# Two-layer conditioned hybrid block with attention, pooling and spatial gating branches

A Trainium2 kernel in Tile, and a series of changes to it. Each change is traced through the code, then its result is given.

The kernel streams weight pieces through SP DMAs into `raw`, `sb` or `u6` tiles. `run_items` walks the list of items: it loads ahead, splits most weights into F32R high and low halves on ACT and DVE, and runs the PE products, three per pair of halves in `three`. Longer chains, namely K and Q normalisation, attention, pooling and spatial gating, are Python generators in `side`, advanced by `step_side` between items or finished by `drain`. Work postponed by a set number of items sits in `later`, and attention postpones its transposes and value products in `pend`. Tile orders the engines by the tiles that they share and gives each tile a slot of its tag, with 20 slots for `u6`, 6 for `s2` and 8 PSUM banks.

## The inputs

The reference program's inputs, by name, type and shape:

~~~text
x_prompt: float32 [1, 128, 2048]
x_sample: float32 [1, 256, 2048]
cache_k: float32 [1, 2, 128, 2, 128]
cache_v: float32 [1, 2, 128, 2, 128]
c: float32 [1, 2048]
c_ctx: float32 [2048]
norm_w: float32 [2, 2048]
w_ada: float32 [2, 2048, 6144]
b_ada: float32 [2, 6144]
w_in: float32 [2, 2048, 5120]
q_norm_w: float32 [2, 128]
k_norm_w: float32 [2, 128]
sgu_norm_w: float32 [2, 512]
w_sgu: float32 [2, 4, 128, 128]
b_sgu: float32 [2, 4, 128]
w_pool: float32 [2, 4, 128, 128]
pool_scale: float32 [2, 512]
w_br_a: float32 [2, 1024, 2048]
w_br_b: float32 [2, 512, 2048]
w_br_c: float32 [2, 512, 2048]
w_merge: float32 [2, 2048, 6144]
b_merge: float32 [2, 6144]
w_out: float32 [2, 2048, 2048]
final_norm_w: float32 [2048]
~~~

## The kernel

This version passes the check below. Parts that the changes do not touch are left out, as marked.

~~~python
from contextlib import ExitStack
import concourse.bass as bass
import concourse.tile as tile
from concourse import mybir
from concourse.masks import make_identity
from concourse._compat import with_exitstack
F32 = mybir.dt.float32
F32R = mybir.dt.float32r
I32 = mybir.dt.int32
AF = mybir.ActivationFunctionType
ALU = mybir.AluOpType
AX = mybir.AxisListType
P = 128
D = 2048
KC = D // P
T = 384
EPS = 1e-6
SC = 128 ** -0.5
DEPTH = 2
C_Q, C_K, C_GA, C_U, C_VB, C_GB, C_Z, C_GC = 0, 1024, 1536, 2560, 3072, 3584, 4096, 4608
ZW = 408
N_STREAM = 674
GROUPS = ((0, 0, 128), (1, 128, 384))
@with_exitstack
def hybrid_kernel(ctx: ExitStack, tc: tile.TileContext, x_t, cond_t, cond, vecs_t, cache_kt, cache_v, w_stream,
                  q_norm_w, k_norm_w, sgu_pool_t, b_sgu, rope_tab, edge_tab, y_t, state_k, state_v, order):
    nc = tc.nc
    PE, ACT, DVE, POOL, SP = nc.tensor, nc.scalar, nc.vector, nc.gpsimd, nc.sync
    ctx.enter_context(tc.manual_schedule())
    const = ctx.enter_context(tc.tile_pool(name="const", bufs=1))
    lay = ctx.enter_context(tc.tile_pool(name="lay", bufs=2))
    wraw = ctx.enter_context(tc.tile_pool(name="wraw", bufs=6))
    wsplit = ctx.enter_context(tc.tile_pool(name="wsplit", bufs=3))
    big = ctx.enter_context(tc.tile_pool(name="big", bufs=20))
    mid = ctx.enter_context(tc.tile_pool(name="mid", bufs=6))
    sbp = ctx.enter_context(tc.tile_pool(name="sbp", bufs=4))
    small = ctx.enter_context(tc.tile_pool(name="small", bufs=16))
    psum = ctx.enter_context(tc.tile_pool(name="psum", bufs=8, space=bass.MemoryType.PSUM))
    uid = [0]
    def nm(s):
        uid[0] += 1
        return f"{s}_{uid[0]}"
    def unit(dt=F32, shape=(P, 4, T)):
        return big.tile(list(shape), dt, tag="u6", name=nm("u"))
    def s2(shape=(P, 512)):
        return mid.tile(list(shape), F32, tag="s2", name=nm("s"))
    def sm(n):
        return small.tile([P, 16], F32, tag="sm", name=nm("m"))[:, :n]
    def bank():
        return psum.tile([P, 512], F32, tag="b", name=nm("b"))
    def rsqrt_from_sum(ss, n, width, out, scratch):
        v, a = scratch
        DVE.tensor_scalar(v, ss, 1.0 / n, EPS, ALU.mult, ALU.add)
        DVE.tensor_scalar(a.bitcast(I32), v.bitcast(I32), 1, None, ALU.logical_shift_right)
        DVE.tensor_scalar(out.bitcast(I32), a.bitcast(I32), -1.0, float(0x5F3759DF), ALU.mult, ALU.add)
        for _ in range(3):
            DVE.tensor_tensor(a, out, out, ALU.mult)
            DVE.scalar_tensor_tensor(a, a, -0.5, v, ALU.mult, ALU.mult)
            DVE.scalar_tensor_tensor(out, a, 1.5, out, ALU.add, ALU.mult)
    def split_to(dst_h, dst_l, src):
        ACT.activation(dst_h, src, AF.Copy)
        DVE.tensor_tensor(dst_l, src, dst_h.bitcast(F32), ALU.subtract)
    ident = const.tile([P, P], F32, name="ident")
    make_identity(nc, ident[:])
    ones = const.tile([P, P], F32, name="ones")
    POOL.memset(ones[:], 1.0)
    eps = const.tile([P, 1], F32, name="eps")
    POOL.memset(eps[:], EPS)
    sel = const.tile([P, 2], F32, name="sel")
    DVE.tensor_reduce(sel[:], ident.rearrange("p (c r) -> p r c", r=32)[:, 0:2, :], axis=AX.X, op=ALU.add)
    scT = const.tile([P, KC, 32], F32, name="scT")
    DVE.memset(scT[:], 0.0)
    edge = const.tile([P, 4, 4, 8], F32, name="edge")
    rope = const.tile([P, 2, 2, P], F32, name="rope")
    cols = []
    def load_vectors():
        raw = s2((P, 128))
        SP.dma_start(raw[:, 0:32], cond_t)
        cl = const.tile([P, 2, P], F32, name="cols")
# ... lines 80 to 88 left out
        def vec_load():
            SP.dma_start(cl[:], vecs_t)
        def halve():
            for c in cols:
                DVE.tensor_scalar(c["merge"], c["merge"], 0.5, None, ALU.mult)
# ... lines 94 to 96 left out
    mods = [const.tile([P, 48, 2], F32, name=f"mods{l}") for l in range(DEPTH)]
    part = const.tile([P, 48, 2], F32, name="part")
    sB = {}
    scrap = const.tile([P, 1024], mybir.dt.bfloat16, name="scrap")
    def spread_cond():
        def chunk(g, q):
            sl = sB[g, q // 2][:, (q % 2) * 512:(q % 2 + 1) * 512]
            sg = s2()
            ACT.activation(sg[:], sl, AF.Tanh, scale=0.5)
            DVE.tensor_scalar(sg[:], sg[:], 0.5, 0.5, ALU.mult, ALU.add)
            DVE.tensor_tensor(sl, sl, sg[:], ALU.mult)
        return [lambda g=g, q=q: chunk(g, q) for q in range(4) for g in range(2)]
    def load_cond():
        for g in range(2):
            for hf in range(2):
                sB[g, hf] = sbp.tile([P, 1024], F32, tag="sb", name=nm("sb"))
                POOL.dma_start(sB[g, hf][:], cond[g, hf * 1024:(hf + 1) * 1024].partition_broadcast(P))
    xt_dram = [x_t, tc.dram_tile([4, P, 4, T], F32, name="xt")]
    items = []
    later = {}
    side = []
    pos = [0]
    def after(fn, delay=1):
        later.setdefault(pos[0] + delay, []).append(fn)
    def step_side():
        while side:
            try:
                next(side[0])
                return
            except StopIteration:
                side.pop(0)
    def drain(gen):
        for _ in gen:
            pass
        if gen in side:
            side.remove(gen)
    class Item:
        def __init__(self, srcs, mm=None, pre=None, post=None, split=True, before=None, wide=False):
            self.srcs, self.mm, self.pre, self.post, self.split = srcs, mm, pre, post, split
            self.before, self.wide, self.ready = before, wide, None
            self.width, self.H, self.early = 1024, None, False
    loaded = [0]
    lowq = []
    midq = []
    have = set()
    def midpoint():
        while midq:
            midq.pop(0)()
    held = {"sb": 0, "u": 0, "raw": 0}
    def load_upto(n, first=False):
        while loaded[0] < min(n, len(items)):
            it = items[loaded[0]]
            if it.wide:
                kind = "sb" if first and held["sb"] < 4 else "u"
            else:
                kind = "raw"
            if first and held[kind] >= {"sb": 4, "u": 9, "raw": 6}[kind]:
                return
            held[kind] += 1
            it.kind = kind
            loaded[0] += 1
            if kind == "sb":
                it.raw = sbp.tile([P, 1024], F32, tag="sb", name=nm("sb"))
            elif kind == "u":
                it.raw = unit(shape=(P, 1024))
            else:
                it.raw = wraw.tile([P, 1024], F32, tag="raw", name=nm("raw"))
            n_col = it.srcs[-1][1]
            SP.dma_start(it.raw[:, :n_col], w_stream[len(order), :, :n_col])
            order.append(it.srcs)
    def do_split(it, near=True):
        ready = not it.ready or it.ready()
        if it.pre and ready and not it.early:
            it.pre(it)
        if it.split and not it.H and (ready or (it.early and near)):
            it.H = wsplit.tile([P, 1024], F32R, tag="H", name=nm("H"))
            it.L = wsplit.tile([P, 1024], F32R, tag="L", name=nm("L"))
            if loaded[0] and it is items[6]:
                DVE.tensor_copy(it.H[:, :it.width], it.raw[:, :it.width])
                DVE.tensor_tensor(it.L[:, :it.width], it.raw[:, :it.width], it.H[:, :it.width].bitcast(F32),
                                  ALU.subtract)
            else:
                split_to(it.H[:, :it.width], it.L[:, :it.width], it.raw[:, :it.width])
        if it.pre and ready and it.early:
            it.pre(it)
        return ready and (not it.split or it.H is not None)
    def run_items(n_wide, wide_ahead, ahead=5, ahead_split=2):
        n = len(items)
        for i, it in enumerate(items):
            it.idx = i
        sp, inflight = 0, 0
        for i in range(n):
            while lowq and lowq[0][0].idx < i:
                lowq.pop(0)[1]()
            if i < n_wide:
                load_upto(min(i + 1 + wide_ahead, n_wide + ahead), True)
            else:
                load_upto(i + 1 + ahead)
            pos[0] = i
            it = items[i]
            inflight -= it.split
            if i + 1 < n_wide and items[i + 1].early:
                def ahead_of(j=i + 1):
                    nonlocal sp, inflight
                    if sp == j and j < loaded[0] and do_split(items[j]):
                        inflight += 1
                        sp += 1
                midq.append(ahead_of)
            while sp < n and (sp <= i or i >= n_wide and inflight + items[sp].split <= ahead_split) and sp < loaded[0]:
                if not do_split(items[sp], sp <= i + 1):
                    assert sp > i
                    break
                inflight += items[sp].split
                sp += 1
            if it.before:
                it.before()
            if it.mm:
                it.mm(it)
            midpoint()
            held[it.kind] -= 1
            if it.post:
                it.post()
            while i < n_wide and sp <= i + 2 and sp < loaded[0] and inflight + items[sp].split <= ahead_split:
                if not do_split(items[sp], sp <= i + 1):
                    break
                inflight += items[sp].split
                sp += 1
            if i < 6:
                idle = bank()
                for _ in range(3):
                    PE.matmul(idle[:, 0:P], ones[:], ident[:], start=True, stop=True)
                midpoint()
            for fn in later.pop(i, []):
                fn()
            step_side()
            if it.split and lowq:
                lowq.pop(0)[1]()
        i = n
        while later:
            pos[0] = i
            for fn in later.pop(i, []):
                fn()
            i += 1
    def three(ps, lh, ll, rh, rl, first, last):
        PE.matmul(ps, lh, rh, start=first, stop=False)
        PE.matmul(ps, lh, rl, start=False, stop=False)
        PE.matmul(ps, ll, rh, start=False, stop=last)
    def hslice(u, kk, t):
        return u[kk // 4][:, kk % 4, t * P:(t + 1) * P]
    def tok_strip(w, col, h, post, sizes=(2,) * 8):
        st = {}
        def mk(k0, nk):
            def mm(it):
                if k0 == 0:
                    st["ps"] = [bank() for _ in range(3)]
                for k in range(nk):
                    if k:
                        midpoint()
                    kk = k0 + k
                    cs = slice(k * 512, (k + 1) * 512)
                    if it.early:
                        for q, (a, b) in enumerate(((0, it.H), (0, it.L), (1, it.H))):
                            for t in range(3):
                                PE.matmul(st["ps"][t][:], hslice(h[a], kk, t), b[:, cs], start=(kk == 0 and q == 0),
                                          stop=(kk == 15 and q == 2))
                        continue
                    for t in range(3):
                        three(st["ps"][t][:], hslice(h[0], kk, t), hslice(h[1], kk, t), it.H[:, cs], it.L[:, cs],
                              kk == 0, kk == 15)
            return mm
        out, k0 = [], 0
        for nk in sizes:
            it = Item([(0, 512 * nk, w, k0, nk, col, 512)], mk(k0, nk),
                      post=(lambda: post(st["ps"])) if k0 + nk == 16 else None)
            it.width = 512 * nk
            it.chunks = list(range(k0, k0 + nk))
            out.append(it)
            k0 += nk
        return out
    def t_strip(w, col, act, K, post, before=None, i0=0):
        st = {}
        n_p = K // 512
        def mk(i):
            def mm(it):
                if i == i0:
                    st["ps"] = [bank() for _ in range(2)]
# ... lines 283 to 298 left out
    def ada_strip(l, c0, n=4, late=0):
# ... lines 300 to 302 left out
        def mk(i):
            def mm(it):
                if i == 0:
                    st["ps"] = bank()
                for k in range(nk):
                    kk = nk * i + k
                    cg = kk % 4
                    PE.matmul(st["ps"][32 * cg:32 * cg + 32, :w], scT[:, kk, :], it.raw[:, k * w:(k + 1) * w],
                              start=(kk < 4), stop=(kk >= 12))
            return mm
        def post():
            e = s2()
            ACT.activation(e[:, :w], st["ps"][:, :w], AF.Copy)
            def fin():
                pc = bank()
                m = mods[l][:, c0:c0 + n, :]
                src = m
                if n == 1:
                    PE.matmul(pc[:, 0:2], e[:, 0:P], sel[:], start=True, stop=True)
                    src = pc[:, 0:2].rearrange("p (k r) -> p k r", r=2)
                else:
                    for j in range(n):
                        PE.transpose(pc[:, j * P:(j + 1) * P], e[:, j * P:(j + 1) * P], ident[:])
                    DVE.tensor_reduce(m, pc[:, 0:w].rearrange("p (k c r) -> p k r c", c=4, r=32)[:, :, 0:2, :],
                                      axis=AX.X, op=ALU.add)
                DVE.tensor_tensor(m, src, cols[l]["ada"][:, c0:c0 + n].unsqueeze(2).to_broadcast([P, n, 2]), ALU.add)
                have.update((l, k) for k in range(c0, c0 + n))
                if c0 >= 32:
                    DVE.tensor_scalar(m, m, 0.25, None, ALU.mult)
                if 16 <= c0 < 32:
                    DVE.scalar_tensor_tensor(
                        m, m, 1.0, cols[l]["norm"][:, c0 - 16:c0 - 16 + n].unsqueeze(2).to_broadcast([P, n, 2]),
                        ALU.add, ALU.mult)
            midq.append(fin)
# ... lines 337 to 342 left out
            def pre(it):
                for g in range(2):
                    lowq.append((it, lambda g=g: step(it, g)))
# ... lines 346 to 361 left out
    def mix(base, extra, every, skip=0):
        out = []
        ex = list(extra)
        for j, b in enumerate(base):
            out.append(b)
            if j >= skip and (j - skip) % every == every - 1 and ex:
                out.append(ex.pop(0))
        return out, ex
    def token_sums(part):
        ps = bank()
        for t in range(3):
            PE.matmul(ps[:, 2 * t:2 * t + 2], part[:, t * P:(t + 1) * P], ones[:, 0:2], start=True, stop=True)
        return ps[:, 0:6]
    def mean_of(acc):
        v = sm(6)
        DVE.tensor_scalar(v, token_sums(acc), 1.0 / D, EPS, ALU.mult, ALU.add)
        return v
    def rstd_of(v0, last):
        v, y, a = sm(6), sm(6), sm(6)
        DVE.scalar_tensor_tensor(v, token_sums(last), 1.0 / D, v0, ALU.mult, ALU.add)
        ACT.activation(y, v, AF.Sqrt)
        DVE.reciprocal(y, y)
        DVE.tensor_tensor(a, y, y, ALU.mult)
        DVE.scalar_tensor_tensor(a, a, -0.5, v, ALU.mult, ALU.mult)
        DVE.scalar_tensor_tensor(y, a, 1.5, y, ALU.add, ALU.mult)
        return y
    def spread_rstd(rs):
        pr = bank()
        for t in range(3):
            PE.matmul(pr[:, t * P:(t + 1) * P], rs[:, 2 * t:2 * t + 1].to_broadcast([P, P]), ident[:],
                      start=True, stop=True)
        return pr
    def h_chunks(l, kks, xT, rb, h):
        ts = []
        for kk in kks:
            if rb is None:
                ts.append(xT[kk // 4][:, kk % 4, :])
                continue
            t = s2()
            pr = state.pop("pr", None) if kk == 1 else state.get("pr")
            DVE.tensor_tensor(t[:, :T], xT[kk // 4][:, kk % 4, :], (rb if pr is None else pr)[:, :T], ALU.mult)
            ts.append(t)
            if kk == 1:
                DVE.tensor_copy(rb[:, :T], pr[:, :T])
        for kk, t in zip(kks, ts):
            f = s2()
            dh, dl = h[0][kk // 4][:, kk % 4, :], h[1][kk // 4][:, kk % 4, :]
            for g, lo, hi in GROUPS:
                sh, a = mods[l][:, kk, g:g + 1], mods[l][:, 16 + kk, g:g + 1]
                ACT.activation(dh[:, lo:hi], t[:, lo:hi], AF.Identity, bias=sh, scale=a)
                DVE.tensor_scalar(f[:, lo:hi], t[:, lo:hi], a, sh, ALU.mult, ALU.add)
            DVE.tensor_tensor(dl, f[:, :T], dh.bitcast(F32), ALU.subtract)
    def transpose_heads(raw, nh, dst):
        for hd in range(nh):
            ps = bank()
            for t in range(3):
                PE.transpose(ps[:, t * P:(t + 1) * P], raw[:, t, hd * P:(hd + 1) * P], ident[:])
            ACT.activation(dst(hd), ps[:, :T], AF.Copy)
            yield
    def qk_task(l, raw, nh, w_src, dst, is_k):
        wb = s2((P, 128))
        POOL.dma_start(wb[:, :P], w_src.partition_broadcast(P))
        sq = unit(shape=(P, 3, nh * P))
        ACT.activation(sq[:], raw[:], AF.Square)
        ss, rs = sm(12), sm(12)
        n = 3 * nh
        DVE.tensor_reduce(ss[:, :n], sq.rearrange("p t (h d) -> p (t h) d", d=P), axis=AX.X, op=ALU.add)
        yield
        rsqrt_from_sum(ss[:, :n], 128, n, rs[:, :n], (sm(12)[:, :n], sm(12)[:, :n]))
        if not is_k:
            DVE.tensor_scalar(rs[:, :n], rs[:, :n], SC, None, ALU.mult)
        rv = raw.rearrange("p t (h d) -> p (t h) d", d=P)
        yield
        for i in range(n):
            ACT.activation(rv[:, i, :], rv[:, i, :], AF.Copy, scale=rs[:, i:i + 1])
            if i % 4 == 3:
                yield
        DVE.tensor_tensor(rv, rv, wb[:, :P].unsqueeze(1).to_broadcast([P, n, P]), ALU.mult)
        if is_k:
            POOL.dma_start(state_k[0, l].rearrange("s h d -> s (h d)"), raw[:, 0, :])
        yield
        for t in range(2):
            r4 = raw[:, 1 + t, :].rearrange("p (h b f e) -> p h b f e", b=2, f=2, e=32)
            q4 = sq[:, 1 + t, :].rearrange("p (h b f e) -> p h b f e", b=2, f=2, e=32)
            for b in range(2):
                sn = rope[:, t, 1, b * 64:(b + 1) * 64].rearrange("p (f e) -> p f e", f=2)
                DVE.tensor_tensor(q4[:, :, b], r4[:, :, b, ::-1, :], sn.unsqueeze(1).to_broadcast([P, nh, 2, 32]),
                                  ALU.mult)
            yield
        for t in range(2):
            rt = raw[:, 1 + t, :].rearrange("p (h d) -> p h d", d=P)
            DVE.tensor_tensor(rt, rt, rope[:, t, 0, :].unsqueeze(1).to_broadcast([P, nh, P]), ALU.mult)
        yield
        DVE.tensor_tensor(raw[:, 1:3, :], raw[:, 1:3, :], sq[:, 1:3, :], ALU.add)
        yield
        yield
        yield
        yield from transpose_heads(raw, nh, dst)
    def kv_task(l, raw, kT, v_sb):
        SP.dma_start(kT[:, :, T:512], cache_kt[l])
        SP.dma_start(v_sb[:, 3, :], cache_v[0, l].rearrange("s h d -> s (h d)"))
        if l == 0:
            SP.dma_start(rope[:], rope_tab)
            SP.dma_start(edge[:], edge_tab)
        POOL.dma_start(state_v[0, l].rearrange("s h d -> s (h d)"), v_sb[:, 0, :])
        yield from qk_task(l, raw, 2, k_norm_w[l], lambda hd: kT[:, hd, 0:T], True)
    def attn_task(g, qT, kT, v_sb, out):
        pend = []
        def tick(n):
            while pend and len(pend) > n:
                pend.pop(0)()
        for t in range(3):
            k0, nk, vt = ((0, 128, (0,)), (128, 384, (1, 2, 3)), (128, 384, (1, 2, 3)))[t]
            pT = unit(shape=(P, 3, 512))
            for hd in range(4):
                tick(1)
                ps = bank()
                PE.matmul(ps[:, :nk], qT[:, hd, t * P:(t + 1) * P], kT[:, g, k0:k0 + nk], start=True, stop=True)
                nmx, sums = sm(1), sm(1)
                DVE.tensor_reduce(nmx, ps[:, :nk], axis=AX.X, op=ALU.max, negate=True)
                pr = s2()
                ACT.activation(pr[:, :nk], ps[:, :nk], AF.Exp, bias=nmx, accum_out=sums)
                DVE.reciprocal(sums, sums)
                ACT.activation(pr[:, :nk], pr[:, :nk], AF.Copy, scale=sums)
                def tr(pr=pr, hd=hd, pT=pT, nk=nk):
                    p2 = bank()
                    for kt in range(nk // P):
                        PE.transpose(p2[:, kt * P:(kt + 1) * P], pr[:, kt * P:(kt + 1) * P], ident[:])
                    ACT.activation(pT[:, 0:nk // P, hd * P:(hd + 1) * P],
                                   p2[:, :nk].rearrange("p (k q) -> p k q", q=P), AF.Copy)
                pend.append(tr)
                yield
            def pv(t=t, vt=vt, pT=pT):
                po = bank()
                for i, v in enumerate(vt):
                    PE.matmul(po[:], v_sb[:, v, g * P:(g + 1) * P], pT[:, i, :], start=(i == 0),
                              stop=(i == len(vt) - 1))
                ACT.activation(out[:, :, t * P:(t + 1) * P], po.rearrange("p (h q) -> p h q", q=P), AF.Copy)
            pend.append(pv)
            tick(2)
            yield
        while pend:
            tick(len(pend) - 1)
            yield
    state = {}
    def load_x():
        xT = [unit() for _ in range(4)]
        for u in range(4):
            for q in range(2):
                SP.dma_start(xT[u][:, 2 * q:2 * q + 2, :], x_t[u, :, 2 * q:2 * q + 2, :])
        return xT
    def sum_x(xT):
        ps = bank()
        for u in range(4):
            for q in range(2):
                sq = unit(shape=(P, 2, T))
                ACT.activation(sq[:], xT[u][:, 2 * q:2 * q + 2, :], AF.Square)
                DVE.tensor_tensor(sq[:, 0, :], sq[:, 0, :], sq[:, 1, :], ALU.add)
                PE.matmul(ps[:, :T], ones[:], sq[:, 0, :], start=(u + q == 0), stop=(u + q == 4))
        y, v, a = s2(), s2(), s2()
        ACT.activation(y[:, :T], ps[:, :T], AF.Ln, scale=1.0 / D, bias=eps[:])
        DVE.tensor_scalar(v[:, :T], ps[:, :T], 1.0 / D, EPS, ALU.mult, ALU.add)
# ... lines 524 to 526 left out
        DVE.scalar_tensor_tensor(y[:, :T], a[:, :T], 1.5, y[:, :T], ALU.add, ALU.mult)
        def scale(u, lo, hi):
            t = xT[u][:, lo:hi, :]
            DVE.tensor_tensor(t, t, y[:, :T].unsqueeze(1).to_broadcast([P, hi - lo, T]), ALU.mult)
        scale(0, 0, 1)
        scale(0, 1, 2)
        after(lambda: scale(0, 2, 4), 7)
        for u in range(1, 4):
            after(lambda u=u: scale(u, 0, 4), 4 + 22 * u)
        state["xT"], state["rb"] = xT, None
    def layer(l):
        Wi, Wm, Wo = ("w_in", l), ("w_merge", l), ("w_out", l)
        L = {}
        seq = []
        hH, hL = [None] * 4, [None] * 4
        h = (hH, hL)
        def h_pre(kks):
            def pre(it):
                if kks[0] == 0:
                    L["xT"], L["rb"] = state["xT"], state["rb"]
                if kks[0] % 4 == 0:
                    u = kks[0] // 4
                    hH[u], hL[u] = unit(F32R), unit(F32R)
                h_chunks(l, kks, L["xT"], L["rb"], h)
                if kks[-1] == 15:
                    L.pop("xT")
                    state.clear()
            return pre
        def h_ready(kks):
            return lambda: ((kks[0] > 0 or "rb" in state)
                            and all((l, k + o) in have for k in kks for o in (0, 16)))
        def evac3(dst, ps):
            for t in range(3):
                if t == 1:
                    DVE.tensor_copy(dst[:, t, :], ps[t][:])
                else:
                    ACT.activation(dst[:, t, :], ps[t][:], AF.Copy)
        def kv_post(ps):
            kr = unit(shape=(P, 3, 256))
            v_sb = lay.tile([P, 4, 256], F32, tag="v", name=nm("v"), bufs=1)
            kT = lay.tile([P, 2, 512], F32, tag="kT", name=nm("kT"), bufs=1)
            for t in range(3):
                ACT.activation(kr[:, t, :], ps[t][:, 0:256], AF.Copy)
                DVE.tensor_copy(v_sb[:, t, :], ps[t][:, 256:512])
            L["kT"], L["v"] = kT, v_sb
            side.append(kv_task(l, kr, kT, v_sb))
        def q_post(g):
            def post(ps):
                q = unit(shape=(P, 3, 512))
                evac3(q, ps)
                def task():
                    qT = unit()
                    yield from qk_task(l, q, 4, q_norm_w[l], lambda hd: qT[:, hd, :], False)
                    L["at", g] = unit()
                    yield from attn_task(g, qT, L["kT"], L["v"], L["at", g])
                L["att", g] = task()
                side.append(L["att", g])
            return post
        def lconst():
            lc = unit(shape=(P, 3, 512))
            L["lc"] = lc
            POOL.dma_start(lc[:, 0:2, :], sgu_pool_t[l])
            POOL.dma_start(lc[:, 2, :], b_sgu[l].rearrange("g p -> (g p)").partition_broadcast(P))
        zpad = {}
        def z_post(j):
            def post(ps):
                for n in range(2):
                    g = 2 * j + n
                    z = unit(shape=(P, 3, ZW))
                    for lo, hi in ((0, 8), (136, 144), (400, 408)):
                        POOL.memset(z[:, 0, lo:hi], 0.0)
                    for o, lo, hi in ((8, 0, 128), (16, 128, T)):
                        if "zp" in L:
                            DVE.tensor_tensor(z[:, 0, o + lo:o + hi], ps[n][:, lo:hi], L["zp"][:, g, lo:hi], ALU.add)
                        else:
                            ACT.activation(z[:, 0, o + lo:o + hi], ps[n][:, lo:hi], AF.Copy)
                    zpad[g] = z
                if j == 1:
                    L["pool"] = pool_gen()
                    side.insert(0, L["pool"])
            return post
        def pool_gen():
            dT, lc = unit(), L["lc"]
            for g in range(4):
                z = zpad.pop(g)
                w, cur = 2, 0
                for step in range(g + 1):
                    w = 2 << step
                    n = ZW - w + 1
                    dst = 1 + step % 2
                    DVE.tensor_tensor(z[:, dst, 0:n], z[:, cur, 0:n], z[:, cur, w // 2:w // 2 + n], ALU.add)
                    cur = dst
                o = w // 2
                for e, lo in enumerate((8, 128, 144, 392)):
                    ed = z[:, cur, lo - o:lo - o + 8]
                    DVE.tensor_tensor(ed, ed, edge[:, g, e, :], ALU.mult)
                for lo, a, b in ((8, 0, 128), (144, 128, T)):
                    DVE.scalar_tensor_tensor(dT[:, g, a:b], z[:, cur, lo - o:lo - o + b - a], 1.0 / w,
                                             z[:, 0, lo:lo + b - a], ALU.mult, ALU.subtract)
                yield
            yield
            cpre = unit()
            L["cpre"] = cpre
            for g in range(4):
                ps = bank()
                PE.matmul(ps[:, :T], lc[:, 1, g * P:(g + 1) * P], dT[:, g, :], start=True, stop=True)
                ACT.activation(cpre[:, g, :], ps[:, :T], AF.Copy, scale=cols[l]["pscale"][:, g:g + 1])
                if g < 3:
                    yield
            if "gcp" in L:
                yield
                L["c"] = (unit(F32R), unit(F32R))
                for g in range(4):
                    silu_mul(L["gcp"][:, g, :], cpre[:, g, :], L["c"][0][:, g, :], L["c"][1][:, g, :])
                    if g < 3:
                        yield
        def silu_mul(src, other, dst_h, dst_l):
            sg = s2()
            ACT.activation(sg[:, :T], src, AF.Tanh, scale=0.5)
            DVE.scalar_tensor_tensor(sg[:, :T], sg[:, :T], 1.0, src, ALU.add, ALU.mult)
            DVE.tensor_tensor(sg[:, :T], sg[:, :T], other, ALU.mult)
            DVE.tensor_copy(dst_h, sg[:, :T])
            DVE.tensor_tensor(dst_l, sg[:, :T], dst_h.bitcast(F32), ALU.subtract)
        def spread(fn):
            fn(0)
            after(lambda: fn(1), 1)
        def gc_post(j):
            def post(ps):
                if j == 0:
                    drain(L["pool"])
                    L["c"] = (unit(F32R), unit(F32R))
                def one(n):
                    g = 2 * j + n
                    silu_mul(ps[n][:, :T], L["cpre"][:, g, :], L["c"][0][:, g, :], L["c"][1][:, g, :])
                spread(one)
            return post
        def vb_post(ps):
            ss, rs = sm(3), sm(3)
            for t in range(3):
                sq = s2()
                ACT.activation(sq[:], ps[t][:], AF.Square, accum_out=ss[:, t:t + 1])
            rsqrt_from_sum(ss, 512, 3, rs, (sm(3), sm(3)))
            vc = unit(shape=(P, 3, 512))
            for t in range(3):
                if t == 1:
                    ACT.activation(vc[:, t, :], ps[t][:], AF.Copy, scale=rs[:, t:t + 1])
                else:
                    DVE.tensor_scalar(vc[:, t, :], ps[t][:], rs[:, t:t + 1], None, ALU.mult)
            def sgu():
                lc, mx = L["lc"], unit()
                L["mx"] = mx
                yield
                for g in range(4):
                    ps = bank()
                    for t in range(3):
                        PE.matmul(ps[:, t * P:(t + 1) * P], vc[:, t, g * P:(g + 1) * P],
                                  lc[:, 0, g * P:(g + 1) * P], start=True, stop=True)
                    DVE.scalar_tensor_tensor(
                        mx[:, g, :].rearrange("p (t q) -> p t q", q=P),
                        ps[:, :T].rearrange("p (t q) -> p t q", q=P), cols[l]["sguw"][:, g:g + 1],
                        lc[:, 2, g * P:(g + 1) * P].unsqueeze(1).to_broadcast([P, 3, P]), ALU.mult, ALU.add)
                    if "up" in L:
                        DVE.tensor_tensor(mx[:, g, :], mx[:, g, :], L["up"][:, g, :], ALU.mult)
                    if g < 3:
                        yield
            L["sgu"] = sgu()
            side.insert(0, L["sgu"])
        def u_post(j):
            def post(ps):
                if j == 0:
                    drain(L["sgu"])
                for n in range(2):
                    m = L["mx"][:, 2 * j + n, :]
                    DVE.tensor_tensor(m, m, ps[n][:, :T], ALU.mult)
            return post
        def gb_post(j):
            def post(ps):
                if j == 0:
                    drain(L["sgu"])
                    L["b"] = (unit(F32R), unit(F32R))
                def one(n):
                    g = 2 * j + n
                    silu_mul(ps[n][:, :T], L["mx"][:, g, :], L["b"][0][:, g, :], L["b"][1][:, g, :])
                spread(one)
            return post
        def ga_post(j):
            def post(ps):
                if "a" not in L:
                    L["a"] = ([None, None], [None, None])
                if j in (0, 2):
                    L["a"][0][j // 2], L["a"][1][j // 2] = unit(F32R), unit(F32R)
                    drain(L["att", j // 2])
                def one(n):
                    hd = 2 * j + n
                    silu_mul(ps[n][:, :T], L["at", hd // 4][:, hd % 4, :],
                             L["a"][0][hd // 4][:, hd % 4, :], L["a"][1][hd // 4][:, hd % 4, :])
                spread(one)
            return post
        merged = [None] * 4
        mH, mL = [None] * 4, [None] * 4
        def merge(br, wbr, K, act, first, last, before=None):
            out = []
            for j in range(8):
                G = {}
                def gpost(ps, j=j, G=G):
                    G["g"] = []
                    for n in range(2):
                        g = s2()
                        ch = 2 * j + n
                        ACT.activation(g[:, :T], ps[n][:, :T], AF.Tanh, scale=0.5,
                                       bias=cols[l]["merge"][:, br * 16 + ch:br * 16 + ch + 1])
                        G["g"].append(g)
# ... lines 739 to 760 left out
        def conv(u, k):
            if k == 0:
                mH[u], mL[u] = unit(F32R), unit(F32R)
            split_to(mH[u][:, k, :], mL[u][:, k, :], merged[u][:, k, :])
        class Lazy:
            def __init__(self, key, i):
                self.key, self.i = key, i
            def __getitem__(self, k):
                v = L[self.key][self.i]
                return v[k] if isinstance(v, list) else v
        xn = [None] * 4
        X = {}
        def xload(j):
            r = unit(shape=(P, 2, T))
            POOL.dma_start(r[:], xt_dram[l][j // 2][:, 2 * (j % 2):2 * (j % 2) + 2, :])
            X[j] = r
        def out_post(j):
            def post(ps):
                if j == 0:
                    X["acc"] = s2()
                assert all((l, 32 + 2 * j + n) in have for n in range(2))
                r = X.pop(j)
                def one(n):
                    ch = 2 * j + n
                    if ch % 4 == 0:
                        xn[ch // 4] = unit()
                    dst = xn[ch // 4][:, ch % 4, :]
                    for g, lo, hi in GROUPS:
                        DVE.scalar_tensor_tensor(dst[:, lo:hi], ps[n][:, lo:hi], mods[l][:, 32 + ch, g:g + 1],
                                                 r[:, n, lo:hi], ALU.mult, ALU.add)
                    if ch == 0:
                        ACT.activation(X["acc"][:, :T], dst, AF.Square)
                    else:
                        sq = s2()
                        ACT.activation(sq[:, :T], dst, AF.Square)
                        if ch == KC - 1:
                            X["last"] = sq
                        else:
                            DVE.tensor_tensor(X["acc"][:, :T], X["acc"][:, :T], sq[:, :T], ALU.add)
                    if l + 1 < DEPTH and ch % 4 == 3:
                        POOL.dma_start(xt_dram[l + 1][ch // 4], xn[ch // 4][:])
                    if l + 1 == DEPTH:
                        ACT.activation(dst, dst, AF.Copy, scale=cols[ch // 8]["fin"][:, ch % 8:ch % 8 + 1])
                if j == 7:
                    ACT.activation(sm(1), eps[:], AF.Sqrt)
                    one(0)
                    one(1)
                    if l + 1 < DEPTH:
                        v0 = mean_of(X["acc"])
                        def first():
                            rs = rstd_of(v0, X["last"])
                            def second():
                                pr = spread_rstd(rs)
                                state["xT"], state["rb"], state["pr"] = xn, s2(), pr
                            after(second, 4)
                        after(first, 2)
                    else:
                        final_out(X["acc"], X["last"], xn)
                    return
                spread(one)
                xload(j + 1)
            return post
        def t_part(k0, nk, lo, hi):
            cols_of = [(C_GC, C_U, C_Z)[n // 4] + (n % 4) * P for n in range(lo, hi)]
            w = (hi - lo) * P
# ... lines 826 to 830 left out
            assert nk == 1 or len(srcs) == 1
            def mm(it):
                for pair in range(lo, hi, 2):
                    if pair > lo:
# ... lines 835 to 895 left out
    def final_out(acc, last, xn):
        rb = spread_rstd(rstd_of(mean_of(acc), last))
        for u in range(4):
            for lo, hi in (((0, 1), (1, 2), (2, 4)), ((0, 2), (2, 4)), ((0, 2), (2, 4)), ((0, 2), (2, 3), (3, 4)))[u]:
                y = xn[u][:, lo:hi, :]
                DVE.tensor_tensor(y, y, rb[:, :T].unsqueeze(1).to_broadcast([P, hi - lo, T]), ALU.mult)
                SP.dma_start(y_t[u, :, lo:hi, :], y)
# ... lines 903 to 905 left out
    def ada_pair(c, n):
        return ada_strip(0, 16 + c, n) + ada_strip(0, c, n)
    items += ada_pair(0, 1)
    nexts = [ada_pair(1, 1), ada_pair(2, 2)] + [ada_pair(4 * g, 4) for g in range(1, 4)] + [[]]
    SPREAD = [[2, 2, 0], [0, 0, 8], [0, 4, 4, 8], [4, 4, 4, 4, 0, 0], [4, 4, 4, 4, 0, 0], [0, 0, 0, 0, 0, 0]]
# ... lines 911 to 937 left out
_OUTS = [((4, 128, 4, 384), 'float32'), ((1, 2, 128, 2, 128), 'float32'), ((1, 2, 128, 2, 128), 'float32')]
def _rope_table():
    import numpy as np
    t = np.arange(256)
    inv = (np.float32(10000.0) ** (-np.arange(32, dtype=np.float32) / np.float32(32))).astype(np.float32)
    ar = (t // 64).astype(np.float32)[:, None] * inv[None, :]
    ac = (t % 64).astype(np.float32)[:, None] * inv[None, :]
    cos = np.concatenate([np.cos(ar), np.cos(ar), np.cos(ac), np.cos(ac)], 1)
    sin = np.concatenate([-np.sin(ar), np.sin(ar), -np.sin(ac), np.sin(ac)], 1)
    tab = np.stack([cos, sin], 1).astype(np.float32)
    return np.ascontiguousarray(tab.reshape(2, 128, 2, 128).transpose(1, 0, 2, 3))
def _edge_table():
    import numpy as np
    out = np.zeros((4, 4, 8))
    for g, w in enumerate((2, 4, 8, 16)):
        for e, (n, t0) in enumerate(((128, 0), (128, 120), (256, 0), (256, 248))):
            t = np.arange(t0, t0 + 8)
            out[g, e] = w / (np.clip(t + w - w // 2, 0, n) - np.clip(t - w // 2, 0, n))
    return np.ascontiguousarray(np.broadcast_to(out.astype(np.float32), (128, 4, 4, 8)))
def kernel(**inputs):
# ... lines 958 to 980 left out
    for name, src in srcs:
        a = src if name == "w_stream" else _np.ascontiguousarray(src)
        arrays[f"in_{name}_dram"] = a
        args.append(nc.dram_tensor(f"in_{name}_dram", a.shape, _mybir.dt.from_np(a.dtype), kind="ExternalInput").ap())
    for i, (shape, dtype) in enumerate(_OUTS):
        dt = _mybir.dt.from_np(_np.dtype(dtype))
        args.append(nc.dram_tensor(f"out_{i}_dram", shape, dt, kind="ExternalOutput").ap())
# ... lines 988 to 1004 left out
~~~

## The check

Each version is built for the chip and then run in the instruction-level simulator with its race detector on. The run must end, and the outputs must be finite and agree with the reference within bounds. A version can fail by a data race (a PSUM bank conflict among them), a semaphore race, a deadlock, NaN or inf, wrong values, a read of memory that it has not written, or a refusal by the build. The simulator fills memory that was never written with NaN and refuses most reads of bytes that still belong to an earlier tile. Tile gives a tile its slot at its first write; tiles of one tag take their slots in the order in which the code first writes them, while other ready work may be reordered; a deadlock over slots is found when the kernel is built.

## Change 1, to the kernel above

This one passes the check and is taken as given; later changes start from it.

~~~diff
--- before.py
+++ after.py
@@ -20,6 +20,7 @@
 C_Q, C_K, C_GA, C_U, C_VB, C_GB, C_Z, C_GC = 0, 1024, 1536, 2560, 3072, 3584, 4096, 4608
 ZW = 408
 N_STREAM = 674
+V_PAIR = 0
 GROUPS = ((0, 0, 128), (1, 128, 384))
 @with_exitstack
 def hybrid_kernel(ctx: ExitStack, tc: tile.TileContext, x_t, cond_t, cond, vecs_t, cache_kt, cache_v, w_stream,
@@ -228,7 +229,8 @@
                 midpoint()
             for fn in later.pop(i, []):
                 fn()
-            step_side()
+            if it.mm:
+                step_side()
             if it.split and lowq:
                 lowq.pop(0)[1]()
         i = n
@@ -457,9 +459,12 @@
         yield
         yield
         yield from transpose_heads(raw, nh, dst)
-    def kv_task(l, raw, kT, v_sb):
+    def kv_task(l, raw, kT, v_sb, v_lo, v_x):
         SP.dma_start(kT[:, :, T:512], cache_kt[l])
-        SP.dma_start(v_sb[:, 3, :], cache_v[0, l].rearrange("s h d -> s (h d)"))
+        old = v_sb[:, 3, :] if v_lo is None else s2()[:, 0:256]
+        SP.dma_start(old, cache_v[0, l].rearrange("s h d -> s (h d)"))
+        if v_lo is not None:
+            after(lambda: split_to(v_sb[:, 3, :], v_lo[:, 3, :], old), 2)
         if l == 0:
             SP.dma_start(rope[:], rope_tab)
             SP.dma_start(edge[:], edge_tab)
@@ -472,7 +477,9 @@
                 pend.pop(0)()
         for t in range(3):
             k0, nk, vt = ((0, 128, (0,)), (128, 384, (1, 2, 3)), (128, 384, (1, 2, 3)))[t]
-            pT = unit(shape=(P, 3, 512))
+            v_hi, v_lo = v_sb
+            pT = unit(F32 if v_lo is None else F32R, (P, 3, 512))
+            pL = None if v_lo is None else unit(F32R, (P, 3, 512))
             for hd in range(4):
                 tick(1)
                 ps = bank()
@@ -483,19 +490,25 @@
                 ACT.activation(pr[:, :nk], ps[:, :nk], AF.Exp, bias=nmx, accum_out=sums)
                 DVE.reciprocal(sums, sums)
                 ACT.activation(pr[:, :nk], pr[:, :nk], AF.Copy, scale=sums)
-                def tr(pr=pr, hd=hd, pT=pT, nk=nk):
+                def tr(pr=pr, hd=hd, pT=pT, pL=pL, nk=nk):
                     p2 = bank()
                     for kt in range(nk // P):
                         PE.transpose(p2[:, kt * P:(kt + 1) * P], pr[:, kt * P:(kt + 1) * P], ident[:])
-                    ACT.activation(pT[:, 0:nk // P, hd * P:(hd + 1) * P],
-                                   p2[:, :nk].rearrange("p (k q) -> p k q", q=P), AF.Copy)
+                    dst, src = pT[:, 0:nk // P, hd * P:(hd + 1) * P], p2[:, :nk].rearrange("p (k q) -> p k q", q=P)
+                    ACT.activation(dst, src, AF.Copy)
+                    if pL is not None:
+                        DVE.tensor_tensor(pL[:, 0:nk // P, hd * P:(hd + 1) * P], src, dst.bitcast(F32), ALU.subtract)
                 pend.append(tr)
                 yield
-            def pv(t=t, vt=vt, pT=pT):
+            def pv(t=t, vt=vt, pT=pT, pL=pL):
                 po = bank()
                 for i, v in enumerate(vt):
-                    PE.matmul(po[:], v_sb[:, v, g * P:(g + 1) * P], pT[:, i, :], start=(i == 0),
-                              stop=(i == len(vt) - 1))
+                    vh = v_hi[:, v, g * P:(g + 1) * P]
+                    if pL is None:
+                        PE.matmul(po[:], vh, pT[:, i, :], start=(i == 0), stop=(i == len(vt) - 1))
+                    else:
+                        three(po[:], vh, v_lo[:, v, g * P:(g + 1) * P], pT[:, i, :], pL[:, i, :], i == 0,
+                              i == len(vt) - 1)
                 ACT.activation(out[:, :, t * P:(t + 1) * P], po.rearrange("p (h q) -> p h q", q=P), AF.Copy)
             pend.append(pv)
             tick(2)
@@ -563,13 +576,21 @@
                     ACT.activation(dst[:, t, :], ps[t][:], AF.Copy)
         def kv_post(ps):
             kr = unit(shape=(P, 3, 256))
-            v_sb = lay.tile([P, 4, 256], F32, tag="v", name=nm("v"), bufs=1)
+            pair = l >= V_PAIR
+            v_sb = lay.tile([P, 4, 256], F32R if pair else F32, tag="v", name=nm("v"), bufs=1)
+            v_lo = unit(F32R, (P, 4, 256)) if pair else None
+            v_x = s2() if pair else v_sb[:, 0, :]
             kT = lay.tile([P, 2, 512], F32, tag="kT", name=nm("kT"), bufs=1)
             for t in range(3):
                 ACT.activation(kr[:, t, :], ps[t][:, 0:256], AF.Copy)
-                DVE.tensor_copy(v_sb[:, t, :], ps[t][:, 256:512])
-            L["kT"], L["v"] = kT, v_sb
-            side.append(kv_task(l, kr, kT, v_sb))
+                if pair:
+                    split_to(v_sb[:, t, :], v_lo[:, t, :], ps[t][:, 256:512])
+                    if t == 0:
+                        DVE.tensor_copy(v_x[:, 0:256], ps[t][:, 256:512])
+                else:
+                    DVE.tensor_copy(v_sb[:, t, :], ps[t][:, 256:512])
+            L["kT"], L["v"] = kT, (v_sb, v_lo)
+            side.append(kv_task(l, kr, kT, v_sb, v_lo, v_x))
         def q_post(g):
             def post(ps):
                 q = unit(shape=(P, 3, 512))
~~~

## Change 2, on top of change 1

~~~diff
--- before.py
+++ after.py
@@ -468,7 +468,7 @@
         if l == 0:
             SP.dma_start(rope[:], rope_tab)
             SP.dma_start(edge[:], edge_tab)
-        POOL.dma_start(state_v[0, l].rearrange("s h d -> s (h d)"), v_sb[:, 0, :])
+        POOL.dma_start(state_v[0, l].rearrange("s h d -> s (h d)"), v_x[:, 0:256])
         yield from qk_task(l, raw, 2, k_norm_w[l], lambda hd: kT[:, hd, 0:T], True)
     def attn_task(g, qT, kT, v_sb, out):
         pend = []
@@ -490,7 +490,7 @@
                 ACT.activation(pr[:, :nk], ps[:, :nk], AF.Exp, bias=nmx, accum_out=sums)
                 DVE.reciprocal(sums, sums)
                 ACT.activation(pr[:, :nk], pr[:, :nk], AF.Copy, scale=sums)
-                def tr(pr=pr, hd=hd, pT=pT, pL=pL, nk=nk):
+                def tr(pr=pr, hd=hd, pT=pT, nk=nk):
                     p2 = bank()
                     for kt in range(nk // P):
                         PE.transpose(p2[:, kt * P:(kt + 1) * P], pr[:, kt * P:(kt + 1) * P], ident[:])
~~~

The change stores `state_v` from the unsplit copy `v_x` and has `tr` take `pL` from the enclosing scope instead of a default argument. Two things are to be checked: whether `v_x` keeps token tile 0 of V in its `s2` slot until the DMA has read it, and whether each deferred `tr` writes the `pL` that the `pv` of the same `t` reads.

`V_PAIR` is 0, so `pair` is true in both layers and `v_x` is an `s2` tile. `kv_post` fills columns 0:256 from `ps[0]` with `DVE.tensor_copy(v_x[:, 0:256], ps[t][:, 256:512])`, and `kv_task` reads those columns before its first `yield`. Tile makes the DMA wait for the copy and keeps the slot until the DMA has read it, so this place holds.

`tr` now looks up `pL` when it is called, and each `t` rebinds that name. At `t` = 0 the four heads leave heads 2 and 3 in `pend`; `pv` is appended and `tick(2)` runs head 2. Head 3 runs in `tick(1)` of head 0 at `t` = 1, after the rebinding, so it writes columns 384:512 of the new `pL`.

The next `tick(1)` runs `pv` of `t` = 0, whose default argument is the old `pL`. `three` streams `pL[:, i, :]`, all 512 columns, but only 0:384 were written. Columns 384:512 still belong to an earlier `u6` tile; a chip would add products of its stale values to head 3.

Verdict: it reads memory that it has not written, or goes out of bounds.

Result: the version read memory that it had not written, or went out of bounds.

~~~text
RuntimeError: Attempt to read data for sbuf tensor u_531_3078 (id: 423) accessed memory that's potentially conflicting with
  - u_367_2049 (line 45, id: 287)
~~~

## Change 3, on top of change 1

~~~diff
--- before.py
+++ after.py
@@ -20,7 +20,7 @@
 C_Q, C_K, C_GA, C_U, C_VB, C_GB, C_Z, C_GC = 0, 1024, 1536, 2560, 3072, 3584, 4096, 4608
 ZW = 408
 N_STREAM = 674
-V_PAIR = 0
+V_PAIR = 1
 GROUPS = ((0, 0, 128), (1, 128, 384))
 @with_exitstack
 def hybrid_kernel(ctx: ExitStack, tc: tile.TileContext, x_t, cond_t, cond, vecs_t, cache_kt, cache_v, w_stream,
@@ -468,7 +468,7 @@
         if l == 0:
             SP.dma_start(rope[:], rope_tab)
             SP.dma_start(edge[:], edge_tab)
-        POOL.dma_start(state_v[0, l].rearrange("s h d -> s (h d)"), v_sb[:, 0, :])
+        POOL.dma_start(state_v[0, l].rearrange("s h d -> s (h d)"), v_x[:, 0:256])
         yield from qk_task(l, raw, 2, k_norm_w[l], lambda hd: kT[:, hd, 0:T], True)
     def attn_task(g, qT, kT, v_sb, out):
         pend = []
@@ -490,7 +490,7 @@
                 ACT.activation(pr[:, :nk], ps[:, :nk], AF.Exp, bias=nmx, accum_out=sums)
                 DVE.reciprocal(sums, sums)
                 ACT.activation(pr[:, :nk], pr[:, :nk], AF.Copy, scale=sums)
-                def tr(pr=pr, hd=hd, pT=pT, pL=pL, nk=nk):
+                def tr(pr=pr, hd=hd, pT=pT, nk=nk):
                     p2 = bank()
                     for kt in range(nk // P):
                         PE.transpose(p2[:, kt * P:(kt + 1) * P], pr[:, kt * P:(kt + 1) * P], ident[:])
~~~

The change limits the V split to layer 1, stores `state_v` from `v_x`, and drops `pL` from the default arguments of `tr`. Two things are to be checked: whether every column block of a `pL` that `pv` reads has been written by the `tr` calls of that `t`, and whether layer 0, with `v_lo` None, gets valid `v_x`, `old` and `pT` operands.

With `V_PAIR` = 1, `pL` is a tile only in layer 1. `attn_task` rebinds the name at the top of each `t`, while `tr` has lost its own copy and finds whichever tile the name means when `tick` calls it. For `t` = 0, heads 0 to 2 are transposed before the rebinding. Head 3 and `pv` remain in `pend` through the `yield`.

At `t` = 1, head 0's `tick(1)` calls head 3 of `t` = 0: `dst` is right, being built on the default `pT`, but the subtraction goes to `t` = 1's `pL`. Head 1's `tick(1)` then calls `pv` of `t` = 0 with its default `pL`. Its block 384:512 has no writer, and the second matmul of `three` reads all 512 columns, including bytes of the slot's earlier tile. A chip would use those stale bytes too.

In layer 0, `v_x` is `v_sb[:, 0, :]`, `old` is `v_sb[:, 3, :]`, and `pT` is F32. `pL` is None at every `t`, so the lookup does no harm and that layer holds. The break is in layer 1.

Verdict: it reads memory that it has not written, or goes out of bounds.

Result: the version read memory that it had not written, or went out of bounds.

~~~text
RuntimeError: Attempt to read data for sbuf tensor u_1826_11625 (id: 1497) accessed memory that's potentially conflicting with
  - u_1614_10203 (line 45, id: 1318)
~~~

## Change 4, on top of change 1

~~~diff
--- before.py
+++ after.py
@@ -20,7 +20,7 @@
 C_Q, C_K, C_GA, C_U, C_VB, C_GB, C_Z, C_GC = 0, 1024, 1536, 2560, 3072, 3584, 4096, 4608
 ZW = 408
 N_STREAM = 674
-V_PAIR = 0
+V_PAIR = 1
 GROUPS = ((0, 0, 128), (1, 128, 384))
 @with_exitstack
 def hybrid_kernel(ctx: ExitStack, tc: tile.TileContext, x_t, cond_t, cond, vecs_t, cache_kt, cache_v, w_stream,
@@ -468,7 +468,7 @@
         if l == 0:
             SP.dma_start(rope[:], rope_tab)
             SP.dma_start(edge[:], edge_tab)
-        POOL.dma_start(state_v[0, l].rearrange("s h d -> s (h d)"), v_sb[:, 0, :])
+        POOL.dma_start(state_v[0, l].rearrange("s h d -> s (h d)"), v_x[:, 0:256])
         yield from qk_task(l, raw, 2, k_norm_w[l], lambda hd: kT[:, hd, 0:T], True)
     def attn_task(g, qT, kT, v_sb, out):
         pend = []
~~~

The change limits the V split to layer 1 by setting `V_PAIR` to 1 and stores `state_v` from `v_x` in both layers. Two things are to be checked: whether `v_x` names fully written, unrounded V of token tile 0 in each layer when the DMA reads it, and whether layer 0's F32 tiles and layer 1's F32R tiles can share the single `v` slot in order.

In layer 0 `pair` is false: `v_x` is `v_sb[:, 0, :]`, an F32 view that `DVE.tensor_copy(v_sb[:, t, :], ps[t][:, 256:512])` fills at `t` = 0. In layer 1 it is an `s2` tile, filled in columns 0:256 straight from `ps[0]`, not from the rounded half. Each copy is traced in `kv_post` ahead of the DMA in `kv_task`, so the DMA waits for it and the slot stays until the DMA has read. The DMA stands before the first `yield`; with `old` and `wb` the task has at most three of six `s2` slots, and the read that frees each of those tiles needs neither of the other two.

The `v` tiles are both `[P, 4, 256]` of four-byte elements, 4096 bytes per partition in one slot. Layer 0's last readers are the `pv` matmuls, finished by `drain(L["att", j // 2])` in `ga_post`. Layer 1's first write needs h, whose `h_ready` wants `"rb"`, set by layer 0's `out_post`. The diff moves neither.

Layer 0 also drops `v_lo` and three `pL` tiles per attention task, so `u6` demand only falls.

Verdict: it passes the check.

Result: the version passed the check.
